# A change to a kernel

A Trainium2 kernel in raw Bass for eight cores. Each change is traced through the code before it is run; then its result is given, and at the end why.

## The inputs

From the reference program:

~~~python
D_MODEL = 1024
BATCH = 1
SEQ = 1024
DEPTH = 1
HEAD_DIM = 64
N_HEADS_A = 8
N_HEADS_B = 8
N_KV_B = 2
GQA_GROUP = N_HEADS_B // N_KV_B
D_A = N_HEADS_A * HEAD_DIM
D_B = N_HEADS_B * HEAD_DIM
D_KV_B = N_KV_B * HEAD_DIM
D_MIX = D_A + D_B
SPLITS = (D_A, 2 * D_A, 3 * D_A, 4 * D_A, 4 * D_A + D_B, 4 * D_A + D_B + D_KV_B, 4 * D_A + D_B + 2 * D_KV_B)
D_IN = 4 * D_A + 2 * D_B + 2 * D_KV_B
DIL_PATTERNS = ((128, 1), (512, 4), (2048, 16))
BLOCK = 128
GRID_W = 64
ROPE_THETA = 10000.0
N_BUCKETS = 32
MAX_DISTANCE = 1024
PLE_DIM = 256
EPS = 1e-6
NEG_INF = -1e30
kernel_name = "hybrid_dilated_gqa2drope_encoder_layer"
_drawn_inputs = setup_inputs
def setup_inputs(seed: int = 0) -> dict:
    key = jax.random.key(seed)
    ks = jax.random.split(key, 13)
    f32 = jnp.float32
    x = jax.random.normal(ks[0], (BATCH, SEQ, D_MODEL), f32)
    p = jax.random.normal(ks[1], (DEPTH, BATCH, SEQ, PLE_DIM), f32)
    ln_g = 1.0 + 0.02 * jax.random.normal(ks[2], (DEPTH, D_MODEL), f32)
    w_in = jax.random.normal(ks[3], (DEPTH, D_MODEL, D_IN), f32) * D_MODEL ** -0.5
    qn_a = 1.0 + 0.02 * jax.random.normal(ks[4], (DEPTH, HEAD_DIM), f32)
    kn_a = 1.0 + 0.02 * jax.random.normal(ks[5], (DEPTH, HEAD_DIM), f32)
    qn_b = 1.0 + 0.02 * jax.random.normal(ks[6], (DEPTH, HEAD_DIM), f32)
    kn_b = 1.0 + 0.02 * jax.random.normal(ks[7], (DEPTH, HEAD_DIM), f32)
    w_out = jax.random.normal(ks[8], (DEPTH, D_MIX, D_MODEL), f32) * D_MIX ** -0.5
    w_ple = jax.random.normal(ks[9], (DEPTH, PLE_DIM, D_MODEL), f32) * PLE_DIM ** -0.5
    w_pgate = jax.random.normal(ks[10], (DEPTH, D_MODEL, D_MODEL), f32) * D_MODEL ** -0.5
    rel_bias = 0.5 * jax.random.normal(ks[11], (N_BUCKETS, N_HEADS_A), f32)
    return {"x": x, "p": p, "ln_g": ln_g, "w_in": w_in, "qn_a": qn_a, "kn_a": kn_a,
            "qn_b": qn_b, "kn_b": kn_b, "w_out": w_out, "w_ple": w_ple,
            "w_pgate": w_pgate, "rel_bias": rel_bias}
def setup_inputs(seed=0):
    import zlib
    import numpy as np
    out = dict(_drawn_inputs(seed))
    spreads = {}
    factors = {'ln_g': 8.0,
     'qn_a': 8.0,
     'kn_a': 8.0,
     'qn_b': 8.0,
     'kn_b': 8.0,
     'rel_bias': 2.916,
     'p': 3.567,
     'w_ple': 3.582,
     'w_pgate': 5.101}
    for name, (base, spread) in spreads.items():
        noise = np.random.default_rng([zlib.crc32(name.encode()), seed]).standard_normal(out[name].shape)
        drawn = base * np.exp(spread * noise) if base else spread * noise
        out[name] = __import__('jax').numpy.asarray(drawn.astype(out[name].dtype))
    for name, factor in factors.items():
        out[name] = (out[name] * factor).astype(out[name].dtype)
    return out
~~~

## The kernel

This version passes the check below. Parts that the changes do not touch are left out, as marked.

~~~python
import math
from contextlib import ExitStack
import concourse.bass as bass
import numpy as np
from concourse import mybir
F32 = mybir.dt.float32
F32R = mybir.dt.float32r
ACT = mybir.ActivationFunctionType
ALU = mybir.AluOpType
AX = mybir.AxisListType
CORES = 8
P = 128
SEQ = 1024
D_MODEL = 1024
KT = D_MODEL // P
MT = SEQ // P
HD = 64
NA = NB = 8
NKV = 2
# ... lines 20 to 29 left out
PAD_A = TILES_A * P
# ... lines 31 to 46 left out
SLICES = []
# ... lines 48 to 53 left out
def kvb(k):
    return ("in", k, KVB, 256, MT // 2 * (k == KT - 1))
# ... lines 56 to 58 left out
for step in range(KT):
# ... lines 60 to 67 left out
S_VA = len(SLICES)
SLICES += [("in", k, VA, 512, TILES_A * (k == KT - 1)) for k in range(KT)]
V_LAST = 3
STEPS += [range(S_VA + k, S_VA + k + 1) for k in range(KT - V_LAST)]
S_OUT = len(SLICES)
# ... lines 73 to 82 left out
assert S_OUT > LO_RING and (LO_RING - HI_RING) % 2 == 0
LO_CELLS = LO_RING + PAIRS - RING_PAIRS
ACC1, ACC2, ACC3 = 0, 8, 14
ACC_OUT = 20
LATE = 30
def in_pair(n):
    return S_OUT - LO_RING + 2 * n + 1 if n < LO_ONLY else S_OUT - RING_PAIRS + n
def lo_cell(s):
    if s < S_OUT:
        return s % LO_RING
    n = (s - S_OUT) % PAIRS
    return in_pair(n) % LO_RING if n < RING_PAIRS else LO_RING + n - RING_PAIRS
def by_pool(s):
    return S_OUT <= s < S_OUT + PAIRS or SLICES[s][0] == "in" and SLICES[s][2] == KVB
# ... lines 97 to 107 left out
STATS = {0: (0, 1), 3: (1, 4), 5: (4, MT + 1)}
def stream_pieces():
    pieces = [("x", 0, -KT, KT + 512), ("w", 0, KA, 512), ("x", 0, 512, 512)]
    for s in range(1, S_OUT):
# ... lines 112 to 116 left out
def stream_place(what, index, c0):
    at = 0
    for piece in stream_pieces():
        if piece[:3] == (what, index, c0):
            return at, piece[3]
        at += P * piece[3]
def hybrid_layer(nc, stream, x_rows, pT, w_out, w_ple, w_pgate, rel_bias,
                 gains_c, ident_c, onehot_c, mask_c, cs_c, out):
    ctx = ExitStack()
    with ctx:
        def alloc(stack, name, shape, dt=F32):
            return stack.enter_context(nc.sbuf_tensor(name, shape, dt))
        def sem(name):
            return ctx.enter_context(nc.semaphore(name))
# ... lines 131 to 138 left out
        QBH = alloc(ctx, "QB_high", [P, NKV, NB // 2, P], F32R)
        QBL = alloc(ctx, "QB_low", [P, NKV, NB // 2, P], F32R)
        gates = alloc(ctx, "gates", [P, D_MODEL])
        x_n2 = alloc(ctx, "x_rows2", [P, D_MODEL])
# ... lines 143 to 153 left out
        with ExitStack() as st:
            KTB = alloc(st, "KTB", [P, NKV, SEQ], F32R)
# ... lines 156 to 162 left out
        with ExitStack() as st:
            VB = alloc(st, "VB", [P, MT, NKV, 2 * HD], F32R)
# ... lines 165 to 175 left out
        with ExitStack() as st:
            alloc(st, "raw_0", [P, 8, 512])
            rawKB = alloc(st, "rawKB", [P, MT, NKV, HD])
# ... lines 179 to 193 left out
        with ExitStack() as st:
            tab_k = alloc(st, "tab_k", [P, 4, MT, HD // 2])
        with ExitStack() as st:
            xo = alloc(st, "x_own", [P, D_MODEL])
        alloc(ctx, "place6", [P, D_MODEL])
        tab_q = alloc(ctx, "tab_q", [P, 4, HD // 2])
        cs = alloc(ctx, "cos_sin", [P, 2, MT, HD // 2])
        with ExitStack() as st:
            hT_in = alloc(st, "hT_loaded", [P, KT, 2 * SEQ + HD])
        with ExitStack() as st:
            hT = alloc(st, "hT", [P, KT, 2 * SEQ + HD], F32R)
        with ExitStack() as st:
            yT = alloc(st, "yT", [P, 2, KT, P], F32R)
            PT = alloc(st, "PT", [P, 2, MT, 2, P], F32R)
            U = alloc(st, "U", [P, BIASES, KEYS_A])
            ynat = alloc(st, "ynat", [P, D_MODEL])
            ysum = alloc(st, "y_sum", [P, 2, 4 * HD])
            OTc = alloc(st, "OT_parts", [P, 2, 2 * P])
            OTs = alloc(st, "OT", [P, 2, P])
            with ExitStack() as inner:
                late_ht_in = alloc(inner, "late_ht_loaded", [P, HT_PAIRS, 2, 512])
            late_ht = alloc(st, "late_ht", [P, HT_PAIRS, 2, 512], F32R)
# ... lines 216 to 221 stand in the diff
        rstd = small[:, 26:26 + MT + 1]
        ones = small[:, 35:36]
        negmax = small[:, 40:56]
        den = small[:, 56:72]
        rden = small[:, 72:88]
        ss = small[:, 96:160].rearrange("p (i h) -> p i h", h=8)
        ssk = small[:, 160:176].rearrange("p (m h) -> p m h", h=NKV)
        relb = small[0:N_BUCKETS, 176:184]
        ps = ctx.enter_context(nc.psum_tensor("ps", [P, 8, 512], F32))
        gain_set = sem("gain_set")
        ident_in = sem("ident_in")
        warm_set = sem("warm_set")
        bias_in = sem("bias_in")
        tables_in = sem("tables_in")
        x_in = [sem(f"x_in{k}") for k in range(KT)]
        xn_in = [sem(f"xn_in{i}") for i in range(ROW_BUFFERS)]
        xn_sq = sem("xn_sq")
        x_first = [sem(f"x_first{i}") for i in range(2)]
        relb_split, onehot_set = sem("relb_split"), sem("onehot_set")
        x_hi, x_lo = sem("x_hi"), sem("x_lo")
        w_in_s = [sem(f"w_in_s{i}") for i in range(LO_CELLS)]
        w_hi, w_lo_pool, w_lo_dve = sem("w_hi"), sem("w_lo_pool"), sem("w_lo_dve")
        w_used, acc_ready = sem("w_used"), sem("acc_ready")
        strip_mm, strip_add, strip_out = sem("strip_mm"), sem("strip_add"), sem("strip_out")
        u_in = [sem(f"u_in{i}") for i in range(BIASES)]
        dve, pool = sem("dve"), sem("pool")
        ones_set = sem("ones_set")
        stat_sum = sem("stat_sum")
        x_root, rstd_ready = sem("x_root"), sem("rstd_ready")
        raw_act, raw_dve = sem("raw_act"), sem("raw_dve")
        item_sq, item_red, item_root, item_norm = sem("item_sq"), sem("item_red"), sem("item_root"), sem("item_norm")
# ... lines 253 to 259 stand in the diff
        s_ready, max_done, exp_done = sem("s_ready"), sem("max_done"), sem("exp_done")
        t_ready, pt_hi, pv_done = sem("t_ready"), sem("pt_hi"), sem("pv_done")
        pt_lo = sem("pt_lo")
        ot_out, ot_done, y_ready = sem("ot_out"), sem("ot_done"), sem("y_ready")
        den_inv, gate_div, y_read, y_done = sem("den_inv"), sem("gate_div"), sem("y_read"), sem("y_done")
        yt_ready, yt_hi, yt_lo = sem("yt_ready"), sem("yt_hi"), sem("yt_lo")
        own_in, p_in, p_split = sem("own_in"), sem("p_in"), sem("p_split")
        xn_add, xn_t, xn_hi, xn_lo = sem("xn_add"), sem("xn_t"), sem("xn_hi"), sem("xn_lo")
        gate_ready = sem("gate_ready")
        sig_done, out_calc, out_dma = sem("sig_done"), sem("out_calc"), sem("out_dma")
        weights = {"out": w_out, "ple": w_ple, "pgate": w_pgate}
        def x_part(part, k, c0, c1):
            return hT[:, k, part * (SEQ + HD) + c0:part * (SEQ + HD) + c1]
        def x_raw(k, c0, c1):
            return hT_in[:, k, SEQ + HD + c0:SEQ + HD + c1]
        def late_place(n):
            return (n >= IN_HT) + (n >= IN_KB) + (n >= IN_VB) - 1
        def high(s):
            n, w = (s - S_OUT) % PAIRS, SLICES[s][3]
            if s < S_OUT:
# ... lines 280 to 285 left out
        def low(s):
            n, w = (s - S_OUT) % PAIRS, SLICES[s][3]
            if s < S_OUT or n < RING_PAIRS:
                return lo_ring[:, lo_cell(s), 0:w]
            return (late_ht, late_kb, late_vb)[late_place(n)][:, n - (IN_HT, IN_KB, IN_VB)[late_place(n)], 1, 0:w]
        def loaded(s):
            n, w = (s - S_OUT) % PAIRS, SLICES[s][3]
            if s < S_OUT or n < RING_PAIRS:
                return lo_ring_in[:, lo_cell(s), 0:w]
            return (late_ht_in, late_kb_in, late_vb_in)[late_place(n)][:, n - (IN_HT, IN_KB, IN_VB)[late_place(n)], 1, 0:w]
        def wait_used(eng, s):
            if SLICES[s][4]:
                eng.wait_ge(acc_ready, sum(q[4] for q in SLICES[:s + 1]))
            else:
                eng.wait_ge(w_used, sum(not q[4] for q in SLICES[:s + 1]))
        def wait_split(eng, s):
            eng.wait_ge(w_lo_pool if by_pool(s) else w_lo_dve, split_count(s))
        def high_free(eng, s):
            if HI_RING <= s < S_OUT:
                wait_used(eng, s - HI_RING)
        def low_free(eng, s):
            n = s - S_OUT
# ... lines 308 to 312 left out
            elif n < IN_KB:
                eng.wait_ge(acc_ready, ACC_OUT)
# ... lines 315 to 322 left out
            eng.wait_ge(w_in_s[lo_cell(s)], 16 * loads)
        N_ITEMS = 10
        def strip_bank(b):
            return ps[0:NA, 7 - b % 2, :]
        def item_bank(j):
            return ps[:, 7 - j % 2, :]
        def item_rows(i):
            return slice(0, HD if i == LAST_M else P)
        def stat_of(m):
            return slice(MT, MT + 1) if m == LAST_M else slice(m, m + 1)
        def item_sum_at(step):
            return SUM_STEP.index(step) if step in SUM_STEP else None
        def item_at(step):
            return ITEM_STEPS.index(step) if step in ITEM_STEPS else None
        def by_act(slices):
            return [s for s in slices if not by_pool(s)]
        def slices_of(step):
            if step < KT - 3:
                return by_act(STEPS[step + 2])
# ... lines 342 to 349 stand in the diff
            if i < TILES_A:
                n = P if i != TILES_A - 1 else LAST_A
                return [(bank[ROWS[g], :].rearrange("p (j n) -> p j n", n=P)[:, :, 0:n],
                         KTA[ROWS[g], g, :, i * P:i * P + n]) for g in range(2)]
            if i < 8:
                high = QAH if i == 6 else QBH
                return [(bank[ROWS[g], :].rearrange("p (j n) -> p j n", n=P), high[ROWS[r], g])
                        for g in range(2) for r in (g, 1 - g)]
            return [(bank[ROWS[g], :], KTB[ROWS[g], g, 512 * (i - 8):512 * (i - 8) + 512]) for g in range(NKV)]
        def item_lows(j):
            i = ITEM_ORDER[j]
            if i < TILES_A:
                return [(src, high, KTA[ROWS[1 - g], g, :, i * P:i * P + src.shape[2]])
                        for g, (src, high) in enumerate(item_highs(j))]
            if i < 8:
                low = QAL if i == 6 else QBL
                return [(src, high, low[ROWS[g], g]) for g, (src, high) in enumerate(item_highs(j)[::2])]
            return [(src, high, KTB[ROWS[1 - g], g, 512 * (i - 8):512 * (i - 8) + 512])
                    for g, (src, high) in enumerate(item_highs(j))]
# ... lines 369 to 375 left out
        def tiles_of(u):
            return TILES_A if u >= NB else MT
        def padded_of(u):
            if u < NB:
                return probs[:, u % 2 * SEQ:u % 2 * SEQ + SEQ]
            at = (u - NB) % 3 * PAD_A
            return probs[:, at:at + PAD_A]
# ... lines 383 to 385 left out
            return u - 2 if u < NB + 2 else u - 3
        def s_banks(u):
            b = 6 if u % 2 == 0 else 0
            return ps[:, b:b + 2, :].rearrange("p b n -> p (b n)")
        def t_tiles(u, b):
            return range(4 * b, min(4 * b + 4, tiles_of(u)))
        def pt_place(u, b, part):
            n = len(t_tiles(u, b))
            return (ps[:, 2 + b, 0:n * P].rearrange("p (t q) -> p t q", q=P), PT[:, u % 2, 4 * b:4 * b + n, part, :])
        OT_BANK = ps[:, 4, 0:2 * P]
        Y_BANK = ps[:, 5, :].rearrange("p (i d) -> p i d", d=2 * HD)
        def y_cols(g):
            c0 = D_MODEL // 2 + 256 * g if g < 2 else 256 * (g - 2)
            return slice(c0, c0 + 256)
        YT_PARTS = (((4, 5, 6, 7), 2), ((0, 1), 3), ((2, 3), 4))
        YT_BANKS = (6, 6, 1)
        OUT_BANKS = (7, 0)
        def yt_place(n, part):
# ... lines 404 to 410 stand in the diff
        def out_cols(n):
            c, c0, c1, _ = PARTS[n]
            return slice(512 * c + c0, 512 * c + c1)
        block = ctx.enter_context(nc.Block())
        @block.sync
        def _(sp):
            def piece(what, index, c0):
                at, n = stream_place(what, index, c0)
                return stream[at:at + P * n].rearrange("(p n) -> p n", n=n)
            def load_slice(s):
                w, k, c0, n, _ = SLICES[s]
                low_free(sp, s)
                rows = piece("w", s, c0) if w == "in" else weights[w][0, k * P:(k + 1) * P, c0:c0 + n]
                sp.dma_start(loaded(s), rows).then_inc(w_in_s[lo_cell(s)], 16)
            constants = [(ident[:, :], ident_c, ident_in), (relb, rel_bias, bias_in),
                         (onehot_in[:, :], onehot_c, bias_in), (strip_s[:, :], mask_c, bias_in)]
            constants += [(gains[:, 0:4].rearrange("p g d -> p (g d)"), gains_c.partition_broadcast(P), tables_in), (cs[:, :], cs_c, tables_in)]
            for s in range(S_GATES):
# ... lines 429 to 441 left out
            for dst, src, arrived in constants:
                sp.dma_start(dst, src).then_inc(arrived, 16)
            for s in range(STEPS[1].stop, S_OUT + 2):
# ... lines 445 to 447 left out
            for s in range(S_OUT + 2, S_OUT + 8):
# ... lines 449 to 451 left out
            def load_bias(h):
                if h >= BIASES:
                    sp.wait_ge(max_done, NB + h - BIASES + 1)
                at = f0 = 0
                for n, keys in STRIP_RUNS:
                    sp.dma_start(U[:, h % BIASES, f0:f0 + n * keys].rearrange("p (n k) -> p n k", k=keys),
                                 bass.AP(strip_t, h * STRIP + at, [[1, P], [keys + P - 1, n], [1, keys]]))\
                        .then_inc(u_in[h % BIASES], 16)
                    at += n * (keys + P - 1)
                    f0 += n * keys
            for s in range(S_OUT + 8, S_OUT + IN_KB):
# ... lines 463 to 467 left out
            for s in range(S_OUT + IN_KB, S_OUT + IN_VB):
                load_slice(s)
            load_bias(BIASES)
            for s in range(S_OUT + IN_VB, S_OUT + PAIRS):
# ... lines 472 to 474 left out
            for s in range(S_OUT + PAIRS, NS):
                load_slice(s)
            for n in range(len(PARTS)):
                sp.wait_ge(out_calc, n + 1)
                sp.dma_start(out[:, out_cols(n)], ofin[:, out_cols(n)]).then_inc(out_dma, 16)
            sp.wait_ge(out_dma, 16 * len(PARTS))
        @block.gpsimd
        def _(gp):
            n = [0]
            def link(ins):
                n[0] += 1
                ins.then_inc(pool, 1)
                gp.wait_ge(pool, n[0])
            gp.memset(msx, 1.0)
            gp.memset(ones, 1.0).then_inc(ones_set, 1)
            def zero_pad(j):
                if j < 2:
                    gp.wait_ge(t_ready, 2 * (NB - 2 + j) + 2)
                gp.memset(probs[:, j * PAD_A + KEYS_A:(j + 1) * PAD_A], 0.0).then_inc(pad_zero, 1)
            def split_slice(s):
                slice_in(gp, s)
                high_free(gp, s)
                link(gp.tensor_copy(high(s), loaded(s)))
                gp.tensor_tensor(low(s), loaded(s), high(s).bitcast(F32), ALU.subtract).then_inc(w_lo_pool, 1)
            def ot_add(u):
                gp.wait_ge(ot_out, u + 1)
                if u >= 2:
                    gp.wait_ge(y_ready, u - 1)
                gp.tensor_tensor(OTs[:, u % 2, :], OTc[:, u % 2, 0:P], OTc[:, u % 2, P:], ALU.add)\
                    .then_inc(ot_done, 1)
            def divide_gate(g):
                gt = gates[:, y_cols(g)].rearrange("p (i d) -> p i d", d=HD)
                gp.wait_ge(den_inv, g + 1)
                gp.wait_ge(gate_silu, 1)
                gp.tensor_tensor(gt, gt, rden[:, 4 * g:4 * g + 4].unsqueeze(2).broadcast_to([P, 4, HD]), ALU.mult)\
                    .then_inc(gate_div, 1)
            def gate_heads(g):
                gp.wait_ge(y_read, g + 1)
                gp.wait_ge(gate_div, g + 1)
                gp.tensor_tensor(ynat[:, y_cols(g)], ysum[:, g % 2, :], gates[:, y_cols(g)], ALU.mult)\
                    .then_inc(y_done, 1)
            def split_p():
                gp.wait_ge(p_in, 16)
                link(gp.tensor_copy(pTr[:, 0], pTs[:, :, :]))
                gp.tensor_tensor(pTr[:, 1], pTs[:, :, :], pTr[:, 0].bitcast(F32), ALU.subtract).then_inc(p_split, 1)
            for s in range(S_GATES, S_VA):
                if s == STEPS[2].stop:
                    gp.wait_ge(bias_in, 48)
# ... lines 523 to 529 stand in the diff
                if u == NB - 1:
                    zero_pad(0)
                if u >= 2:
                    ot_add(u - 2)
                if u % 4 == 3 and u >= 7:
                    gate_heads(u // 4 - 1)
                if u == NB - 1:
                    zero_pad(1)
                if u % 4 == 3 and u < UNITS - 1:
                    divide_gate(u // 4)
                if u == 0:
                    zero_pad(2)
                if u == 8:
                    split_p()
                if u in SPLIT_AT:
                    split_slice(S_OUT + SPLIT_AT[u])
            ot_add(UNITS - 2)
            divide_gate(UNITS // 4 - 1)
            ot_add(UNITS - 1)
            gate_heads(UNITS // 4 - 1)
        @block.scalar
        def _(act):
            def hi_slice(s):
                slice_in(act, s)
                high_free(act, s)
                act.activation(high(s), loaded(s), ACT.Copy).then_inc(w_hi, 1)
# ... lines 556 to 566 left out
            for s in range(S_GATES):
                _, k, col, _, _ = SLICES[s]
                if s == 0:
                    for c in range(2):
                        c0, c1 = 512 * c, 512 * c + 512
                        act.wait_ge(x_first[c], 16)
                        act.activation(x_part(0, 0, c0, c1), x_raw(0, c0, c1), ACT.Copy, scale=x_raw(0, -KT, 1 - KT))\
# ... lines 574 to 577 left out
                if col == KA:
                    act.wait_ge(gain_set, 1)
                    act.wait_ge(x_in[k], 16)
                    act.activation(x_part(0, k, 0, SEQ), x_raw(k, 0, SEQ), ACT.Copy, scale=gT[:, k:k + 1])\
# ... lines 582 to 590 left out
            for m in range(0, 8, 2):
                act.wait_ge(acc_ready, ACC1 + m + 1)
                act.activation(raw[:, m, :], ps[:, m, :], ACT.Copy).then_inc(raw_act, 1)
            def item_squares(j):
                i = ITEM_ORDER[j]
                act.wait_ge(raw_dve if i % 2 else raw_act, i // 2 + 1)
                if j >= 2:
                    act.wait_ge(item_red, j - 1)
                rows = item_rows(i)
                act.activation(sq[rows, j % 2, :], raw[rows, i, :], ACT.Square).then_inc(item_sq, 1)
            def item_rooted(j):
                i = ITEM_ORDER[j]
                rows = item_rows(i)
                act.wait_ge(item_red, j + 1)
                act.wait_ge(stat_sum, 3 if 4 <= i < TILES_A else 2 if 1 <= i < 4 else 1)
                act.activation(ss[rows, i, :], ss[rows, i, :], ACT.Sqrt,
                               bias=eps64[rows, stat_of(i if i < TILES_A else 0)]).then_inc(item_root, 1)
            def item_high(j):
                act.wait_ge(item_t, j + 1)
                if j == 8:
                    act.wait_ge(strip_out, 16)
                for src, dst in item_highs(j):
                    ins = act.activation(dst, src, ACT.Copy)
# ... lines 614 to 630 stand in the diff
                    act.activation(gates[:, 512 * c:512 * c + 512], ps[:, 4 + c, :], ACT.Copy,
                                   scale=rstd[:, 0:1]).then_inc(gate_done, 1)
            def kb_square():
                act.wait_ge(kb_raw, MT // 2)
                act.wait_ge(item_norm, ITEM_ORDER.index(7) + 1)
                act.activation(rope_tmp[:, :, :].rearrange("p t n -> p (t n)"),
                               rawKB[:, :, :, :].rearrange("p m h d -> p (m h d)"), ACT.Square).then_inc(kb_sq, 1)
            for step in range(2 * KT):
                if step < KT and item_sum_at(step - 1) is not None:
                    item_rooted(item_sum_at(step - 1))
                if step == 6:
# ... lines 642 to 653 stand in the diff
                    item_squares(item_sum_at(step + 1))
                for s in slices_of(step):
                    hi_slice(s)
                if item_at(step) is not None and step != KT - 1:
                    item_high(item_at(step))
                for m in SQUARES.get(step, ()):
                    square_rows(m)
                for m in SQUARES.get(step, ()):
                    if m + ROW_BUFFERS < MT:
                        load_rows(m + ROW_BUFFERS)
                if step == KT:
                    kb_square()
                if step == KT + 1:
                    act.wait_ge(kb_sum, 1)
                    act.activation(ssk, ssk, ACT.Sqrt).then_inc(kb_root, 1)
# ... lines 669 to 674 stand in the diff
                m = TILE_ORDER[i]
                act.wait_ge(acc_ready, ACC3 + i + 1)
                rows, src = slice(0, P), ps[:, m, :]
                if m == LAST_M:
                    act.activation(va_end[:, :], ps[HD:, m, :], ACT.Copy).then_inc(va_end_out, 1)
                    act.wait_ge(va_end_sum, 1)
                    rows, src = slice(0, HD), va_end[:, :]
                act.activation(VAT[rows, m, :, 0:HD], src.rearrange("p (h d) -> p h d", d=HD), ACT.Copy,
                               scale=rstd[rows, stat_of(m)]).then_inc(va_hi, 1)
            def exp(u):
                dilated = unit(u)[0]
                act.wait_ge(max_done, u + 1)
                if u >= 2 and not dilated:
                    act.wait_ge(t_ready, 2 * probs_before(u) + 2)
                e = probs_of(u)
                src = e if dilated else s_banks(u)
                act.activation(e, src, ACT.Exp, bias=negmax[:, u:u + 1], scale=-1.0, accum_out=den[:, u:u + 1])\
                    .then_inc(exp_done, 1)
            def pt_high(u, b):
# ... lines 694 to 696 left out
                src, dst = pt_place(u, b, 0)
                act.activation(dst, src, ACT.Copy).then_inc(pt_hi, 1)
            def ot_copy(u):
# ... lines 700 to 702 left out
                act.activation(OTc[:, u % 2, :], OT_BANK, ACT.Copy).then_inc(ot_out, 1)
            def yt_high(n):
                act.wait_ge(yt_ready, n + 1)
                src, dst = yt_place(n, 0)
                act.activation(dst, src, ACT.Copy).then_inc(yt_hi, 1)
# ... lines 708 to 727 left out
            for q in range(PAIRS, LATE):
                if q == PAIRS + 3:
                    yt_high(2)
                hi_slice(S_OUT + q)
            for c in range(2):
                act.wait_ge(xn_t, c + 1)
                act.activation(xnT[:, 0, 4 * c:4 * c + 4, :], ps[:, 2 + c, :].rearrange("p (j n) -> p j n", n=P),
                               ACT.Copy).then_inc(xn_hi, 1)
            for q in range(LATE, NS - S_OUT):
                hi_slice(S_OUT + q)
            for n in range(len(PARTS)):
# ... lines 739 to 741 left out
        def _(dv):
# ... lines 743 to 754 left out
            def tables():
# ... lines 756 to 759 left out
                for t, (tab, odd) in enumerate(((0, 0), (1, 1), (1, 0), (0, 1))):
                    dv.tensor_tensor(tab_q[:, t], cs[:, tab, 0], gains[:, 2, odd::2], ALU.mult)
                    ins = dv.tensor_tensor(tab_k[:, t], cs[:, tab],
                                           gains[:, 3, odd::2].unsqueeze(1).broadcast_to([P, MT, HD // 2]),
# ... lines 764 to 792 left out
            for m in range(1, 8, 2):
                dv.wait_ge(acc_ready, ACC1 + m + 1)
                if m == LAST_M:
                    link(dv.tensor_copy(raw[0:HD, m, :], ps[HD:, m, :]))
                    dv.tensor_tensor(raw[0:HD, m, :], ps[0:HD, m, :], raw[0:HD, m, :], ALU.add).then_inc(raw_dve, 1)
                elif m < 7:
                    dv.tensor_copy(raw[:, m, :], ps[:, m, :]).then_inc(raw_dve, 1)
                else:
                    dv.tensor_copy(raw[:, m, :].rearrange("p (j g d) -> p g j d", g=NKV, d=HD),
                                   ps[:, m, :].rearrange("p (g j d) -> p g j d", g=NKV, d=HD)).then_inc(raw_dve, 1)
# ... lines 803 to 827 left out
                    link(ins)
                    tmp = rope_tmp[:, :, 0:256].rearrange("p t (h d) -> p t h d", d=HD // 2)
                    ins = rope(r[:, :, 0::2], r[:, :, 1::2],
                               lambda t: tab_q[:, t].unsqueeze(1).broadcast_to([P, 8, HD // 2]),
                               tmp[:, 0], tmp[:, 1])
                ins.then_inc(item_norm, 1)
            def item_low(j):
                dv.wait_ge(item_hi, j + 1)
                for src, high, dst in item_lows(j):
                    ins = dv.tensor_tensor(dst, src, high.bitcast(F32), ALU.subtract)
                ins.then_inc(item_lo, 1)
            def strip_sum(b):
                n0, n1 = 512 * b, min(512 * b + 512, STRIP)
                dv.wait_ge(strip_mm, b + 1)
                dv.tensor_tensor(strip_s[:, n0:n1], strip_bank(b)[:, 0:n1 - n0], strip_s[:, n0:n1], ALU.add)\
                    .then_inc(strip_add, 1)
            def row_stats(c0, c1):
                dv.wait_ge(xn_sq, min(c1, MT))
                if c1 > MT:
# ... lines 847 to 856 stand in the diff
            def dense_key_sums():
                dv.wait_ge(kb_sq, 1)
                kb2 = rope_tmp[:, :, :].rearrange("p t n -> p (t n)").rearrange("p (i d) -> p i d", d=HD)
                link(dv.tensor_reduce(ssk.rearrange("p m h -> p (m h)"), kb2, AX.X, ALU.add))
                dv.tensor_tensor(ssk, ssk, eps64[:, 0:MT].unsqueeze(2).broadcast_to([P, MT, NKV]), ALU.add)\
                    .then_inc(kb_sum, 1)
            def dense_keys():
                kb = rawKB[:, :, :, :].rearrange("p m h d -> p (m h) d")
                dv.wait_ge(kb_root, 1)
                link(dv.reciprocal(ssk, ssk))
                link(dv.tensor_tensor(kb, kb, ssk.rearrange("p m h -> p (m h)").unsqueeze(2)
                                      .broadcast_to([P, MT * NKV, HD]), ALU.mult))
                tmp = rope_tmp[:, :, :].rearrange("p t (m h d) -> p t m h d", h=NKV, d=HD // 2)
                rope(rawKB[:, :, :, 0::2], rawKB[:, :, :, 1::2],
                     lambda t: tab_k[:, t].unsqueeze(2).broadcast_to([P, MT, NKV, HD // 2]),
                     tmp[:, 0], tmp[:, 1]).then_inc(kb_norm, 1)
            for step in range(2 * KT):
                if step < KT and item_sum_at(step - 1) is not None:
# ... lines 875 to 880 stand in the diff
                    dv.wait_ge(x_root, 1)
                    dv.reciprocal(rstd, rstd).then_inc(rstd_ready, 1)
                    dv.wait_ge(rstd_ready, 1)
# ... lines 884 to 907 stand in the diff
                    dense_key_sums()
                if step == KT + 1:
                    dense_keys()
            def va_low(i):
                m = TILE_ORDER[i]
                rows, src = slice(0, P), ps[:, m, :]
                if m == LAST_M:
                    dv.wait_ge(va_end_out, 1)
                    dv.tensor_tensor(va_end[:, :], ps[0:HD, m, :], va_end[:, :], ALU.add).then_inc(va_end_sum, 1)
                    rows, src = slice(0, HD), va_end[:, :]
                dv.wait_ge(va_hi, i + 1)
                dv.scalar_tensor_tensor(out=VAT[rows, m, :, HD:], in0=src.rearrange("p (h d) -> p h d", d=HD),
                                        scalar=rstd[rows, stat_of(m)], in1=VAT[rows, m, :, 0:HD].bitcast(F32),
                                        op0=ALU.mult, op1=ALU.subtract).then_inc(va_lo, 1)
            def largest(u):
                dilated, h, _, _ = unit(u)
                dv.wait_ge(s_ready, u + 1)
                if not dilated:
# ... lines 926 to 931 left out
                dv.tensor_tensor_reduce(out=probs_of(u), in0=s_banks(u)[:, 0:KEYS_A], in1=bias,
                                        scale=1.0, scalar=3e38, op0=ALU.add, op1=ALU.min,
                                        accum_out=negmax[:, u:u + 1]).then_inc(max_done, 1)
            def pt_low(u, b):
                dv.wait_ge(pt_hi, 2 * u + b + 1)
                src, dst = pt_place(u, b, 1)
                dv.tensor_tensor(dst, src, pt_place(u, b, 0)[1].bitcast(F32), ALU.subtract).then_inc(pt_lo, 1)
# ... lines 939 to 948 left out
            def yt_low(i):
                dv.wait_ge(yt_hi, i + 1)
                src, dst = yt_place(i, 1)
                dv.tensor_tensor(dst, src, yt_place(i, 0)[1].bitcast(F32), ALU.subtract).then_inc(yt_lo, 1)
# ... lines 953 to 975 left out
            def add_x(c):
                cols = slice(512 * c, 512 * c + 512)
                dv.wait_ge(acc_ready, ACC_OUT + c + 1)
                if c == 0:
                    dv.wait_ge(own_in, 16)
                dv.tensor_tensor(xnew[:, cols], ps[:, OUT_BANKS[c], :], xo[:, cols], ALU.add).then_inc(xn_add, 1)
            def xn_low():
                for c in range(2):
                    dv.wait_ge(xn_hi, c + 1)
                    dv.tensor_tensor(xnT[:, 1, 4 * c:4 * c + 4, :], ps[:, 2 + c, :].rearrange("p (j n) -> p j n", n=P),
                                     xnT[:, 0, 4 * c:4 * c + 4, :].bitcast(F32), ALU.subtract).then_inc(xn_lo, 1)
            for q in range(PAIRS, NS - S_OUT):
# ... lines 988 to 995 left out
                lo_slice(S_OUT + q)
            for i, (c, c0, c1, _) in enumerate(PARTS):
                cols = out_cols(i)
                dv.wait_ge(sig_done, i + 1)
                link(dv.tensor_tensor(sg[:, cols], ps[:, 4 + c, c0:c1], sg[:, cols], ALU.mult))
                dv.tensor_tensor(ofin[:, cols], sg[:, cols], xnew[:, cols], ALU.add).then_inc(out_calc, 1)
        @block.tensor
        def _(pe):
# ... lines 1004 to 1011 left out
            def project(s, tiles, bank0, used=True):
                _, k, _, w, done = SLICES[s]
                rhs = [high(s), low(s)]
                for m in tiles:
                    if w == 512:
                        dst, first, signal = ps[:, bank0 + m, :], k == 0, bool(done)
                    else:
                        dst = ps[:, m // 2, w * (m % 2):w * (m % 2) + w]
                        first, signal = k == 0 and m % 2 == 0, done and m % 2 == 1
                    if k == 0:
                        bank_free(s, bank0 + m if w == 512 else m // 2)
                    if w == 512 and m == LAST_M:
                        ins = product_last(dst, k, rhs, first, k == KT - 1)
                    else:
                        ins = product(dst, [x_part(part, k, m * P, (m + 1) * P) for part in range(2)],
                                      rhs, first, k == KT - 1, w != 512)
                    if signal:
                        ins.then_inc(acc_ready, 1)
                if used and not done:
                    ins.then_inc(w_used, 1)
            def bank_free(s, b):
                if s < S_GATES:
                    return
# ... lines 1035 to 1041 stand in the diff
            for _ in range(WARM_UP):
                pe.matmul(ps[:, 0, 0:WARM_COLS], gates[:, 0:P], gates[:, 0:WARM_COLS], start=True, stop=True)
            def first_slice(k):
                w_parts = [high(k), low(k)]
                for part_x, part_w in ((0, 0), (1, 0), (0, 1)):
                    for m in range(TILES_A):
                        if part_x + part_w == 0 and m % 4 == 0:
                            pe.wait_ge(x_hi, k + 2 if k else m // 4 + 1)
                            pe.wait_ge(w_hi, k + 1)
                        if part_x and m % 4 == 0:
                            pe.wait_ge(x_lo, k + 2 if k else m // 4 + 1)
                        if part_w and m == 0:
                            wait_split(pe, k)
                        if m < LAST_M:
                            pe.matmul(ps[:, m, :], x_part(part_x, k, m * P, (m + 1) * P), w_parts[part_w],
                                      start=k + part_x + part_w == 0, stop=False)
                product_last(ps[:, LAST_M, :], k, w_parts, k == 0, False)\
                    .then_inc(w_used, 1)
            for s in range(S_GATES):
# ... lines 1061 to 1081 left out
            def transpose_item(j):
# ... lines 1083 to 1091 left out
                for t in range(4):
                    if i < 8:
                        src = raw[item_rows(i), i, t * P:(t + 1) * P]
                    else:
                        src = rawKB[:, 4 * (i - 8) + t, :, :].rearrange("p h d -> p (h d)")
                    n = src.shape[0]
                    ins = pe.transpose(item_bank(j)[:, t * P:t * P + n], src, ident[0:n, 0:n])
# ... lines 1099 to 1117 left out
            for step in range(2 * KT):
                if item_at(step) is not None and step != KT + 4:
                    transpose_item(item_at(step))
                for s in STEPS[step] if step < len(STEPS) else ():
                    c0 = SLICES[s][2]
                    wait_split(pe, s)
                    if step == KT + 4:
                        project(s, range(3), 0, False)
                        transpose_item(item_at(step))
                        project(s, range(3, TILES_A), 0)
                        continue
                    project(s, range({KVB: MT, VA: TILES_A}.get(c0, 1)), {GA: 4, GB: 5}.get(c0, 0))
                    if s == STEPS[step][0] and step in STRIP_STEPS:
                        strip(STRIP_STEPS[step])
            def transpose_probs(u):
                pe.wait_ge(exp_done, u + 1)
                if u >= NB:
                    pe.wait_ge(pad_zero, min(u - NB + 2, 3))
                for b in range(2):
                    if u >= 1:
                        pe.wait_ge(pt_lo, 2 * (u - 1) + b + 1)
                    elif b == 0:
                        pe.wait_ge(va_lo, 5)
                    for kt in t_tiles(u, b):
                        ins = pe.transpose(ps[:, 2 + b, (kt % 4) * P:(kt % 4 + 1) * P],
                                           padded_of(u)[:, kt * P:(kt + 1) * P], ident[:, :])
                    ins.then_inc(t_ready, 1)
            def values(u):
                dilated, h, _, _ = unit(u)
# ... lines 1147 to 1152 stand in the diff
                    pe.wait_ge(va_zero, 1)
                for kt in range(tiles_of(u)):
                    v = VAT[:, kt, h, :] if dilated else VB[:, kt, h // 4, :]
                    ins = pe.matmul(OT_BANK, v, PT[:, u % 2, kt, :, :].rearrange("p t q -> p (t q)"),
                                    start=kt == 0, stop=kt == tiles_of(u) - 1)
                ins.then_inc(pv_done, 1)
            def transpose_mix(u):
                pe.wait_ge(ot_done, u + 1)
                if u % 4 == 0 and u:
                    pe.wait_ge(y_read, u // 4)
                pe.transpose(Y_BANK[:, u % 4, :], OTs[:, u % 2, :], ident[:, :]).then_inc(y_ready, 1)
            def transpose_y(n):
                blocks, groups = YT_PARTS[n]
                pe.wait_ge(y_done, groups)
                if n == 1:
                    pe.wait_ge(yt_lo, 1)
                if n == 2:
                    pe.wait_ge(max_done, UNITS)
                for j in blocks:
                    ins = pe.transpose(ps[:, YT_BANKS[n], (j % 4) * P:(j % 4 + 1) * P],
                                       ynat[:, j * P:(j + 1) * P], ident[:, :])
                ins.then_inc(yt_ready, 1)
            last = (S_OUT - 3, S_OUT - 2, S_OUT - 1)
# ... lines 1176 to 1189 left out
            def out_product():
                s = S_OUT + out_at[0]
# ... lines 1192 to 1198 left out
                ins = product(ps[:, OUT_BANKS[c], :], [yT[:, part, k, :] for part in range(2)],
                              [high(s), low(s)], k == 4, k == 3)
                ins.then_inc(acc_ready if SLICES[s][4] else w_used, 1)
# ... lines 1202 to 1229 left out
            def embed(c):
                for k in range(2):
                    s = S_PLE + 2 * c + k
                    wait_split(pe, s)
                    ins = product(ps[:, 4 + c, :], [pTr[:, part, k, :] for part in range(2)],
                                  [high(s), low(s)], k == 0, k == 1)
                    ins.then_inc(acc_ready if SLICES[s][4] else w_used, 1)
            def transpose_xnew(c):
                pe.wait_ge(xn_add, c + 1)
                for j in range(4):
                    ins = pe.transpose(ps[:, 2 + c, j * P:(j + 1) * P],
# ... lines 1241 to 1248 left out
            for n, (c, c0, c1, _) in enumerate(PARTS):
# ... lines 1250 to 1280 left out
def shape_constants(core):
# ... lines 1282 to 1292 left out
    return {"ident_c": np.eye(P, dtype=np.float32), "onehot_c": np.concatenate([onehot, onehot]),
            "mask_c": np.repeat(mask[None, :], NA, axis=0),
            "cs_c": np.stack([f(ang).astype(np.float32).reshape(MT, P, HD // 2).transpose(1, 0, 2)
# ... lines 1296 to 1312 left out
    for core in range(CORES):
# ... lines 1314 to 1327 left out
    for core in range(CORES):
        out[0, token_order(core)[:OWN]] = res.results[core]["out_d"]
    return out
~~~

## The check

Each version is built for the chip and then run in the instruction-level simulator with its race detector on. The run must end, and the outputs must be finite and agree with the reference within bounds. A version can fail by a data race, a semaphore race, a deadlock, NaN or inf, wrong values, a read of memory that it has not written, or a refusal by the build. The simulator fills memory that was never written with NaN and refuses most reads of bytes that still belong to an earlier tile. The race detector takes semaphore waits and drains, with what follows from them, as order. Queue order serves between TensorE's matmuls and transposes, except in the row-tile case below; on another engine it does not order a compute instruction's write after an earlier compute instruction's read, whatever the distance. It also counts as data races, when nothing orders them, two engines on one PSUM bank and 32-partition quadrant, reads included; two matmuls from different row tiles of one tiling mode into one bank and quadrant; and two Pool instructions in which different Q7 cores both read or both write the same 16 partitions, the cores being counted from each operand's start partition. A wait on an engine's compute instruction covers its earlier compute instructions. Most reads of SBUF or PSUM bytes last written under another tensor's name are refused, padding included.

## Change 1, to the kernel above

~~~diff
--- before.py
+++ after.py
@@ -216,6 +216,7 @@
             pTs = alloc(st, "pT_stage", [P, 2, P])
             pTr = alloc(st, "pT_split", [P, 2, 2, P], F32R)
         xn = x_n + [x_n2]
+        rawV = x_n2[:, :].rearrange("p (m c) -> p m c", c=NKV * HD)
         gT = small[:, 0:8]
         msx = small[:, 8:8 + MT + 1]
         eps64 = small[:, 17:17 + MT + 1]
@@ -253,7 +254,8 @@
         kb_sq, kb_sum, kb_root, kb_norm = sem("kb_sq"), sem("kb_sum"), sem("kb_root"), sem("kb_norm")
         gate_silu = sem("gate_silu")
         item_t, item_hi, item_lo = sem("item_t"), sem("item_hi"), sem("item_lo")
-        kb_raw, vb_hi, vb_lo, gate_done = sem("kb_raw"), sem("vb_hi"), sem("vb_lo"), sem("gate_done")
+        kb_raw, v_raw, gate_done = sem("kb_raw"), sem("v_raw"), sem("gate_done")
+        vb_hi, vb_lo = sem("vb_hi"), sem("vb_lo")
         va_end_out, va_end_sum = sem("va_end_out"), sem("va_end_sum")
         va_hi, va_lo = sem("va_hi"), sem("va_lo")
         low_zero, pad_zero, va_zero = sem("low_zero"), sem("pad_zero"), sem("va_zero")
@@ -342,8 +344,7 @@
             gates_7 = by_act(STEPS[KT - 1])
             if step < KT - 1:
                 return gates_7[:2] if step == KT - 3 else gates_7[2:] + [S_VA]
-            at = S_VA + step - KT + 2
-            return {KT + 3: (at, at + 1), KT + 4: (at + 1,)}.get(step, range(at, at + (step < KT + 3)))
+            return [S_VA + k for k in {KT - 1: (1,), KT: (2,), KT + 1: (3, 4), KT + 2: (5,), KT + 3: (6, 7)}.get(step, ())]
         ROWS = [slice(0, HD), slice(HD, P)]
         def item_highs(j):
             i, bank = ITEM_ORDER[j], item_bank(j)
@@ -404,7 +405,7 @@
             blocks = YT_PARTS[n][0]
             bank = ps[:, YT_BANKS[n], :].rearrange("p (j n) -> p j n", n=P)
             return bank[:, blocks[0] % 4:blocks[0] % 4 + len(blocks)], yT[:, part, blocks[0]:blocks[-1] + 1, :]
-        PARTS = ((0, 0, 512, 6), (1, 0, 256, 7), (1, 256, 512, 0))
+        PARTS = ((0, 0, 512, 6), (1, 0, 384, 7), (1, 384, 512, 0))
         def gate_bank(n):
             _, c0, c1, bank = PARTS[n]
             return ps[:, bank, 0:c1 - c0]
@@ -523,7 +524,7 @@
                     gp.tensor_copy(onehot[:, :], onehot_in[:, :]).then_inc(onehot_set, 1)
                 if by_pool(s):
                     split_slice(s)
-            wait_split(gp, S_OUT - 1)
+            gp.wait_ge(vb_lo, MT)
             for s in range(S_OUT, S_OUT + EARLY):
                 split_slice(s)
             for u in range(UNITS):
@@ -614,17 +615,17 @@
                 ins.then_inc(item_hi, 1)
             item_squares(0)
             item_squares(1)
-            def kv_out():
+            def keys_out():
                 for b in range(MT // 2):
                     act.wait_ge(acc_ready, ACC2 + b + 1)
                     kv = ps[:, b, :].rearrange("p (t c) -> p t c", t=2)
                     act.activation(rawKB[:, 2 * b:2 * b + 2, :, :].rearrange("p t h d -> p t (h d)"),
                                    kv[:, :, 0:NKV * HD], ACT.Copy).then_inc(kb_raw, 1)
-                    for t in range(2):
-                        m = 2 * b + t
-                        act.activation(VB[:, m, :, 0:HD],
-                                       kv[:, t, NKV * HD:].rearrange("p (h d) -> p h d", d=HD),
-                                       ACT.Copy, scale=rstd[:, m:m + 1]).then_inc(vb_hi, 1)
+            def vb_high():
+                act.wait_ge(v_raw, MT // 2)
+                for m in range(MT):
+                    act.activation(VB[:, m, :, 0:HD], rawV[:, m, :].rearrange("p (h d) -> p h d", d=HD),
+                                   ACT.Copy, scale=rstd[:, m:m + 1]).then_inc(vb_hi, 1)
             def gates_out():
                 for c in range(2):
                     act.wait_ge(acc_ready, ACC2 + 5 + c)
@@ -642,12 +643,12 @@
                     act.wait_ge(stat_sum, 3)
                     act.activation(rstd, msx, ACT.Sqrt).then_inc(x_root, 1)
                 if step == KT - 1:
+                    keys_out()
+                    item_high(item_at(step))
                     act.wait_ge(rstd_ready, 1)
-                    kv_out()
+                    gates_out()
                     item_rooted(6)
-                    item_high(item_at(step))
                     item_squares(7)
-                    gates_out()
                 if step == KT:
                     item_rooted(7)
                 if item_sum_at(step + 1) is not None and 0 < step < KT - 1:
@@ -669,6 +670,7 @@
                 if step == KT + 3:
                     act.wait_ge(gate_done, 2)
                     act.activation(gates[:, :], gates[:, :], ACT.Silu).then_inc(gate_silu, 1)
+                    vb_high()
                     act.wait_ge(ones_set, 1)
                     act.activation(small[:, 36:37], ones, ACT.Exp)
             def va_high(i):
@@ -847,10 +849,15 @@
                     link(dv.tensor_copy(msx[0:HD, MT:], msx[P - HD:, MT - 1:MT]))
                 link(dv.tensor_scalar(msx[:, c0:c1], msx[:, c0:c1], 1.0 / D_MODEL, EPS, ALU.mult, ALU.add))
                 dv.tensor_scalar(eps64[:, c0:c1], msx[:, c0:c1], HD * EPS, None, ALU.mult).then_inc(stat_sum, 1)
+            def values_out():
+                for b in range(MT // 2):
+                    dv.wait_ge(acc_ready, ACC2 + b + 1)
+                    kv = ps[:, b, :].rearrange("p (t c) -> p t c", t=2)
+                    dv.tensor_copy(rawV[:, 2 * b:2 * b + 2, :], kv[:, :, NKV * HD:]).then_inc(v_raw, 1)
             def vb_low():
                 for m in range(MT):
-                    dv.wait_ge(vb_hi, 2 * (m // 2) + 2)
-                    src = ps[:, m // 2, :].rearrange("p (t g h d) -> p t g h d", t=2, g=2, d=HD)[:, m % 2, 1]
+                    dv.wait_ge(vb_hi, m + 1)
+                    src = rawV[:, m, :].rearrange("p (h d) -> p h d", d=HD)
                     dv.scalar_tensor_tensor(out=VB[:, m, :, HD:], in0=src, scalar=rstd[:, m:m + 1],
                                             in1=VB[:, m, :, 0:HD].bitcast(F32), op0=ALU.mult,
                                             op1=ALU.subtract).then_inc(vb_lo, 1)
@@ -875,6 +882,8 @@
                     item_normed(item_sum_at(step - 1))
                 if step == KT:
                     item_normed(7)
+                if step == KT - 1:
+                    values_out()
                 if item_sum_at(step) is not None and step < KT:
                     item_sums(item_sum_at(step))
                 if step == 6:
@@ -884,24 +893,25 @@
                 if step in STRIP_STEPS and step < 3:
                     strip_sum(STRIP_STEPS[step])
                 if step == KT - 1:
-                    vb_low()
+                    item_low(item_at(step))
                     item_normed(6)
-                    item_low(item_at(step))
                 for s in slices_of(step):
                     lo_slice(s)
                 if step == 3:
                     strip_sum(STRIP_STEPS[step])
                 if step == KT - 1:
                     item_sums(7)
+                if step == KT + 3:
+                    vb_low()
                 if step == 0:
                     row_stats(*STATS[step])
                     bias_table()
                     tables()
+                if item_at(step) is not None and step != KT - 1:
+                    item_low(item_at(step))
                 if step == KT + 5:
                     dv.wait_ge(item_t, N_ITEMS)
                     dv.memset(VAT[HD:, LAST_M].bitcast(F32), 0.0).then_inc(va_zero, 1)
-                if item_at(step) is not None and step != KT - 1:
-                    item_low(item_at(step))
                 if step in STATS and step:
                     row_stats(*STATS[step])
                 if step == KT:
@@ -1035,7 +1045,8 @@
                 if s < S_VA:
                     pe.wait_ge(raw_dve if b % 2 else raw_act, b // 2 + 1)
                 elif b < 4:
-                    pe.wait_ge(vb_lo, 2 * b + 2)
+                    pe.wait_ge(kb_raw, b + 1)
+                    pe.wait_ge(v_raw, b + 1)
                 else:
                     pe.wait_ge(gate_done, b - 3)
             pe.wait_ge(warm_set, 1)
@@ -1147,6 +1158,7 @@
                 pe.wait_ge(pt_lo, 2 * u + 2)
                 if u == 0:
                     pe.wait_ge(va_lo, TILES_A)
+                    pe.wait_ge(vb_lo, MT)
                 if u >= 1:
                     pe.wait_ge(ot_out, u)
                 if u == NB:
~~~

### Trace

1. The diff, hunk by hunk.
 - `rawV`: a new view of `x_n2` (1024 columns as 8 x 128).
 - Semaphores: `v_raw` is added; `vb_hi` and `vb_lo` stay.
 - `slices_of`: the schedule of VA slices 1 to 7 over steps KT-1..KT+3.
 - `PARTS`: the second column half splits at 384 instead of 256 (banks 7 and 0).
 - Pool: before the `EARLY` splits, `vb_lo` >= MT replaces `wait_split(gp, S_OUT - 1)`.
 - ACT: `kv_out` becomes `keys_out` (PSUM banks 0-3 to `rawKB`) and `vb_high` (`rawV` to `VB`). Step KT-1 is reordered, and `vb_high` moves to KT+3.
 - DVE: new `values_out` (banks 0-3 to `rawV`), `vb_low` reads `rawV` and moves to KT+3, steps KT-1 and KT+5 are reordered.
 - PE: `bank_free` for b < 4 waits on `kb_raw` and `v_raw`; `values(0)` waits on `vb_lo` >= MT.

2. `rawV` storage. `x_n2` is `[P, D_MODEL]` and comes from `ctx`, so its bytes keep that name. c = NKV*HD = 128 gives m = 8, which equals MT. Does the last row load or square of `x_n2` precede the DVE write? `STATS` has step 5 with (4, MT + 1), and `row_stats` does `dv.wait_ge(xn_sq, min(c1, MT))`, which is 8. DVE therefore waits for every counted square before step 7, and each square follows its row load. DVE's `values_out` comes after this, so the reuse closes on the `xn_sq` wait. The body of `square_rows` is left out.

3. Writes before reads on `rawV`. `values_out` writes two tiles per trip: b = 0 fills m = 0,1; b = 1 fills 2,3; b = 3 fills 6,7. `vb_high` has `act.wait_ge(v_raw, MT // 2)`, a value of 4, reached after the last trip. `vb_low` runs on DVE itself, and its `vb_hi` wait (m + 1: 1, 5, 8 for m = 0, 4, 7) follows ACT's `v_raw` wait, so DVE's own earlier writes are ordered too. Shapes are [128, 2, 64] on both sides. VB's two halves are written by ACT and then DVE, with `vb_hi` between them.

4. PSUM banks 0-3 at step KT-1. Constants: ACC2 = 8, so the four KV banks signal `acc_ready` 9, 10, 11, 12. ACT runs:
 `act.wait_ge(acc_ready, ACC2 + b + 1)`, then an activation reading `kv[:, :, 0:NKV * HD]` from `ps[:, b, :]`, which increments `kb_raw`.
 DVE runs:
 `dv.wait_ge(acc_ready, ACC2 + b + 1)`, then `dv.tensor_copy(..., kv[:, :, NKV * HD:])` from the same `ps[:, b, :]`, which increments `v_raw`.
 The question is what orders these two reads of one bank. For b = 0 both engines need only `acc_ready` >= 9. ACT reads columns 0-127 and 256-383, DVE reads 128-255 and 384-511, all 128 partitions, hence all four quadrants of bank 0. For b = 2 both need 11; for b = 3 both need 12.

5. Is there an indirect order? DVE waits on neither `kb_raw` nor anything ACT increments after `keys_out` before it reaches `values_out`. Ahead of it in step KT-1 stands at most `item_normed(item_sum_at(6))`, whose ACT partner `item_rooted` runs at the head of the step, before `keys_out`. In the other direction, `keys_out` holds no wait on `v_raw`; its only wait is `acc_ready`. The pairs are therefore unordered in both directions on all four trips. Different columns do not help: the Trainium skill's PSUM page says that two different engines on one bank and 32-partition quadrant collide, with ScalarE-read against VectorE-read measured to raise the error at disjoint columns too.

6. What did the former code have? `kv_out` did the key read and both value reads of a bank on ACT, and `vb_low` waited `vb_hi` >= 2 * (m // 2) + 2 before touching the bank. For m = 0 that is 2: both value activations of bank 0 done, and the key activation before them covered. The change removes that hand-over from PSUM, and nothing printed takes its place. This is a data race of the bank kind.

7. PE reuse of banks. For VA with k = 0 and b = 0..3 PE waits for `kb_raw` and `v_raw` at b + 1, so both readers are finished before the overwrite. For b = 4, 5 `gate_done` 1 and 2 cover it. This part is sound.

8. Deadlock check of the reordered step KT-1. ACT needs `acc_ready` 9-12, `item_t`, `rstd_ready` (DVE step 6), then `acc_ready` 13 and 14 for the gates. The last gate slices are split by ACT and DVE in steps 5 and 6, before this. `item_rooted(6)` needs `item_red`, which comes from DVE's `item_sums` in the same step before DVE's `item_normed(6)`. No cycle shows in printed lines.

9. `slices_of`. Slices run 1; 2; 3,4; 5; 6,7, ascending and complete, with slice 0 at step 6, and ACT and DVE share the list. Slice 7 moves from KT+4 to KT+3. `high_free` waits on slice s - HI_RING; HI_RING's value is left out, so that wait is not settled here.

10. Pool and PE tail. DVE's `lo_slice` calls at KT+3, slices 6 and 7 included, precede `vb_low`, so `vb_lo` = 8 covers the removed `wait_split` on slice S_OUT - 1. `values(0)` waits `vb_lo` 8, which is reached once.

11. `PARTS`. Widths 512, 384 and 128 each fit one bank, and the columns tile 0-1024 once. `out_cols` and `gate_bank` derive from the tuple. The gate product's lines are left out.

12. Weighing. The bank sharing of step 4 holds on every schedule, since no wait separates the two engines, and it is met at step KT-1, before the KT+3 changes matter. Values would likely agree if nothing overlapped, but the detector treats reads by two engines on one bank and quadrant as a race. The forecast is a data race on PSUM banks 0-3 between `keys_out` and `values_out`.

Verdict before the run: it fails with a data race (chance of passing: 4 in 100).

### Result

The version failed with a data race.

~~~text
PsumBankConflict: PSUM bank conflict (core 0): DVE READ(ps) and the earlier Activation READ(ps) both use PSUM bank 0, partitions 0-31, and nothing orders them: the earlier instruction is Activation instruction #98 and engine DVE is only synchronized with Activation instructions through #97.
Prior Instruction I-712 : ACT Activation wait:S[acc_ready]>=9 out=[dt.float32@rawKB_set:[[1024, 128], [1, 256]]] in=[dt.float32@ps_set:[[4096, 128], [256, 2], [1, 128]], 0, 1, 0] func=ActivationFunctionType.Copy  update:S[kb_raw]++1
Current Instruction I-1249 : DVE TensorCopy wait:S[acc_ready]>=9 out=[dt.float32@x_rows2_set:[[1024, 128], [1, 256]]] in=[dt.float32@ps_set+128:[[4096, 128], [256, 2], [1, 128]]]  update:S[v_raw]++1
~~~

## Trying a fix

Steps 4 to 6 of the trace found this fault. The message is their b = 0 pair: `keys_out`'s Activation (`kb_raw`) and `values_out`'s TensorCopy (`v_raw`) both wait for `acc_ready` >= 9. The DVE is ordered only through Activation #97, one short of #98.

~~~diff
--- before.py
+++ after.py
@@ -853,4 +853,5 @@
                 for b in range(MT // 2):
                     dv.wait_ge(acc_ready, ACC2 + b + 1)
+                    dv.wait_ge(kb_raw, b + 1)
                     kv = ps[:, b, :].rearrange("p (t c) -> p t c", t=2)
                     dv.tensor_copy(rawV[:, 2 * b:2 * b + 2, :], kv[:, :, NKV * HD:]).then_inc(v_raw, 1)
~~~

Each `kb_raw` increment marks the end of ACT's read of bank b, so the wait for b + 1 puts the DVE read of that bank after it on all four trips. `keys_out` waits only for `acc_ready`, which PE raises without needing `v_raw`, so no cycle appears. PE still waits for both readers. The remaining risk lies in the untested parts: slices 6 and 7 at KT+3, the Pool wait for `vb_lo`, and the 384-column part, whose users are partly left out. Chance of passing: 83 in 100.

The patched version passed the check.

The run passed, so under the simulator the patch cures the race, and slices 6 and 7, Pool's `vb_lo` wait and the 384 split bring no second fault; the patched version was not run on a chip. It gives up overlap of the two reads within one bank, and the DVE can no longer read a bank before ACT has read it. DVE may still read bank b while ACT reads a later one. DVE's kept `acc_ready` wait and PE's `kb_raw` wait now repeat what `kb_raw` and `v_raw` imply.

## Why change 1 failed

Two different engines may not access one PSUM bank and 32-partition quadrant with nothing ordering them, reads included. The rule is in the check and on the Trainium skill's PSUM page. Before the change, `vb_low` waited for `vb_hi`, which covered ACT's three reads of the bank.

The fault is real on a chip if the reads overlap: the page reports `PSUM_COLLISION` for such reads at disjoint columns, mostly with wrong data.

The trace in hindsight. The forecast before the first run was right, and steps 4 and 5 decided it. The message reports bank 0; banks 1 to 3 have the same code. Step 2 rested on the left-out `square_rows`, step 9 on the left-out HI_RING, step 11 on the left-out gate product lines. The patched version keeps the `rawV` reuse, the slice schedule, the 384 split and Pool's `vb_lo` wait, so under the simulator those doubts close; step 8's finding of no cycle holds there too. Step 7's PE wait on both counts was sound.

To carry over. When a change moves part of a PSUM bank's evacuation to a second engine, check for a wait between the two readers themselves: a shared wait on the producer releases both, and disjoint columns of one bank and quadrant still collide.
